# Two-layer transformer trunk: dilated and stick-breaking attention, convolutional gated feed-forward

A Trainium2 kernel in Tile, and a series of changes to it. Each change is traced through the code, then its result is given.

The kernel keeps activations transposed, features on partitions and 512 tokens on the free axis, and runs two layers of mixing and feed-forward. Most weight products split both operands into a high and a low F32R part and sum three TensorE products in PSUM; the gates, the query and key projections of the dilated attention and most `up` products use a Strassen scheme over operands that `b_ops` prepares. ScalarE rounds, copies and evaluates functions, VectorE subtracts and combines, GpSimd shares the additions, and DMA streams the weights into the "raw" tag, from which `wsplit` writes the "w" tiles. All SBUF and PSUM tiles come from tagged pools with fixed slot counts ("g", "v", "b", "x", "att", "acc" and others), and a new tile of a tag whose slots are all held waits until an older one has had its last reader. Data dependencies order the engines, and `tc.issue_after` adds a few queue-order edges.

## The inputs

The reference program's inputs, by name, type and shape:

~~~text
x: float32 [1, 512, 1024]
positions: int32 [1, 512]
norm_mix: float32 [2, 1024]
w_in: float32 [2, 1024, 5120]
b_gate: float32 [2, 2048]
w_proj_a: float32 [2, 256, 1024]
w_proj_b: float32 [2, 256, 1024]
w_out: float32 [2, 1024, 1024]
norm_ffn: float32 [2, 1024]
w_up: float32 [2, 1024, 5632]
conv_w: float32 [2, 3, 2816]
conv_b: float32 [2, 2816]
w_down: float32 [2, 2816, 1024]
norm_final: float32 [1024]
~~~

## The kernel

This version passes the check below.

~~~python
import math
from contextlib import ExitStack, nullcontext
import numpy as np
import concourse.bass as bass
import concourse.tile as tile
from concourse import mybir
from concourse._compat import with_exitstack
F32 = mybir.dt.float32
F32R = mybir.dt.float32r
BF16 = mybir.dt.bfloat16
I32 = mybir.dt.int32
AF = mybir.ActivationFunctionType
ALU = mybir.AluOpType
AX = mybir.AxisListType
PSUM = bass.MemoryType.PSUM
L = 2
T = 512
D = 1024
KD = 8
FF = 2816
MF = 22
EPS = 1e-5
NEG = -1e30
GROUPS = (4, 4, 4, 4, 3, 3)
ND = 3
V_CHUNKS = (6, 7, 8, 11)
NRING = 12
NG = 13
NVT = 6
NB = 32
NRAW = 5
H = (slice(0, 256), slice(256, 512))
LNEXP = "natural_log_exp_and_others"
MIX_ORDER = (("gate", 0), ("gate", 1), ("gate", 2), ("p", 0), ("gate", 3), ("p", 1), ("p", 2), ("p", 3))
CONVS = {0: (0, 1), 1: (2, 3, 4)}
RB_K = 4
SB_K = 4
SB_K0 = 3
SS_M, RB_M = 1, 7
NV = 120
MAGIC = 12582912.0
PI_LO = 3.1415925
C_ID, C_M0, C_M2, C_TRI, C_STR, C_INV, C_SGN = 0, 128, 384, 512, 640, 768, 769
C_N = 770
SHUF = [i + 8 if i % 16 < 8 else i - 8 for i in range(32)]
def ffn_order():
    out, prev, g0 = [], None, 0
    for n in GROUPS:
        for i in range(n):
            out.append(("up", g0, n, g0 + i))
            if prev:
                out += [("dn", *prev, c) for c in range(4 * i // n, 4 * (i + 1) // n)]
        prev, g0 = (g0, n), g0 + n
    return out + [("dn", *prev, c) for c in range(2)]
def weight_plan():
    plan = []
    c256 = lambda c: [(256 * c, 256 * c + 256)]
    for c in (9, 10, 11, 6, 0, 3, 7, 1, 4, 8, 2, 5):
        plan.append(("in", range(KD), c256(c)))
    for what, mp in MIX_ORDER:
        if what == "gate":
            plan.append(("in", range(KD), c256(12 + mp)))
            plan.append(("in", range(KD), c256(16 + mp)))
        else:
            plan.append(("p", range(4), c256(mp)))
    for c in range(4):
        plan.append(("out", range(KD), c256(c)))
    for what, g0, n, c in ffn_order():
        if what == "up":
            plan.append(("up", range(KD), [(128 * c, 128 * c + 128), (FF + 128 * c, FF + 128 * c + 128)]))
        elif g0 + n < MF:
            plan.append(("dn", range(g0, g0 + n), c256(c)))
        else:
            plan.append(("dn", range(g0, g0 + n), [(512 * c, 512 * c + 512)]))
    return plan
def plan_cols(p):
    return len(p[1]) * sum(b - a for a, b in p[2])
def shape_constants():
    c = np.zeros((128, C_N), np.float32)
    p = np.arange(128)[:, None]
    f = np.arange(128)[None, :]
    c[:, C_ID:C_ID + 128] = p == f
    c[:, C_M0:C_M0 + 128] = np.where(f >= p, 0.0, NEG)
    c[:, C_M0 + 128:C_M0 + 256] = np.where(f <= p, 0.0, NEG)
    c[:, C_M2:C_M2 + 128] = np.where((f <= p) & (p % 4 == f % 4), 0.0, NEG)
    c[:, C_TRI:C_TRI + 128] = np.where(p >= f, -1.0, 0.0)
    c[:, C_STR:C_STR + 128] = np.where(p < f, 0.0, NEG)
    inv = [float.fromhex(h) for h in ("0x1.0p+0", "0x1.8d275ep-3", "0x1.34119p-5", "0x1.ddee9cp-8",
                                      "0x1.72ba44p-10", "0x1.1f91fp-12", "0x1.be2188p-15", "0x1.5a0f4ep-17")]
    for r in range(128):
        c[r, C_INV] = inv[r % 8]
        c[r, C_SGN] = -1.0 if r % 16 < 8 else 1.0
    return c
@with_exitstack
def trunk(ctx: ExitStack, tc: tile.TileContext, xt_d, pos_d, cst_d, vec_d, w_d, out_d):
    nc = tc.nc
    V, S, G, PE = nc.vector, nc.scalar, nc.gpsimd, nc.tensor
    one = ctx.enter_context(tc.tile_pool(name="one", bufs=1))
    wp = ctx.enter_context(tc.tile_pool(name="wp", bufs=3))
    sp = ctx.enter_context(tc.tile_pool(name="sp", bufs=1))
    tp = ctx.enter_context(tc.tile_pool(name="tp", bufs=2))
    dp = ctx.enter_context(tc.tile_pool(name="dp", bufs=1, space=bass.MemoryType.DRAM))
    pa = ctx.enter_context(tc.tile_pool(name="pa", bufs=4, space=PSUM))
    pt = ctx.enter_context(tc.tile_pool(name="pt", bufs=4, space=PSUM))
    cnt = [0]
    def nm(s):
        cnt[0] += 1
        return f"{s}_{cnt[0]}"
    def slot(name, dt=F32):
        return sp.tile([128, 512], dt, tag="g", name=nm(name), bufs=NG)
    def vslot(name, dt=F32):
        return sp.tile([128, 512], dt, tag="v", name=nm(name), bufs=NVT)
    def vslot_r(name):
        return vslot(name, F32R)
    def bslot(name, dt=F32):
        return sp.tile([128, 512], dt, tag="b", name=nm(name), bufs=NB)
    def bslot_r(name):
        return bslot(name, F32R)
    def scratch(name, dt=F32):
        return temp(name, dt, bufs=4, tag="S")
    def temp(name, dt=F32, bufs=None, shape=(128, 512), tag=None):
        return tp.tile(list(shape), dt, tag=tag or name, name=nm(name), bufs=bufs)
    def acc():
        return pa.tile([128, 512], F32, tag="acc", name=nm("acc"))
    def att(name):
        return pt.tile([128, 512], F32, tag="att", name=nm(name))
    cst = one.tile([128, C_N], F32, name="cst")
    vec = one.tile([128, L * NV + 8], F32, name="vec")
    nc.scalar.dma_start(vec, vec_d)
    pre = S.preload_act_table_set(LNEXP)
    x_dram = dp.tile([128, KD, T], F32, name="x_dram")
    def x_tiles():
        return [sp.tile([128, 2, T], F32, tag="x", name=nm("x"), bufs=4) for _ in range(4)]
    xp = x_tiles()
    x = [xp[k // 2][:, k % 2] for k in range(KD)]
    nc.sync.dma_start(xp[0][:, 0], xt_d[:, 0])
    ident = cst[:, C_ID:C_ID + 128]
    ones = one.tile([128, 128], F32, name="ones")
    V.memset(ones, 1.0)
    eps_t = one.tile([128, 1], F32, name="eps_t")
    V.memset(eps_t, EPS)
    half_pi = one.tile([128, 1], F32, name="half_pi")
    V.memset(half_pi, math.pi / 2)
    Ct = one.tile([128, T], F32, name="Ct")
    St = one.tile([128, T], F32, name="St")
    def rope_tables(after):
        pf = temp("pf", tag="s1")
        V.tensor_copy(pf[0:1], pos[0:1])
        ps = att("pos")
        PE.matmul(ps, ones[0:1], pf[0:1], start=True, stop=True)
        ang = temp("t1", tag="s1")
        V.tensor_scalar(ang, ps, cst[:, C_INV:C_INV + 1], None, op0=ALU.mult)
        kf = temp("t2", tag="ss")
        V.tensor_scalar(kf, ang, 1.0 / (2 * math.pi), MAGIC, op0=ALU.mult, op1=ALU.add)
        V.tensor_scalar(kf, kf, -MAGIC, None, op0=ALU.add)
        c1 = 6.28125
        c2 = float(np.float32(np.round((2 * math.pi - c1) * 2.0 ** 20) / 2.0 ** 20))
        c3 = 2 * math.pi - c1 - c2
        for c in (c1, c2, c3):
            V.scalar_tensor_tensor(ang, kf, -c, ang, op0=ALU.mult, op1=ALU.add)
        V.tensor_scalar(ang, ang, PI_LO, -PI_LO, op0=ALU.min, op1=ALU.max)
        ab = temp("t3", tag="ss")
        with tc.issue_after(after):
            S.activation(ab, ang, AF.Abs)
        S.activation(St, ang, AF.Sin)
        last = S.activation(Ct, ab, AF.Sin, bias=half_pi, scale=-1.0)
        V.tensor_scalar(St, St, cst[:, C_SGN:C_SGN + 1], None, op0=ALU.mult)
        return preload(last)
    def nat(ap):
        return ap.rearrange("p (i r) -> p r i", r=4)
    def per(ap):
        return ap.rearrange("p (r i) -> p r i", r=4)
    def norm_split(k, gcol, st):
        h, lo = bslot_r("xh"), bslot_r("xl")
        g = vec[:, gcol + k:gcol + k + 1]
        S.activation(h, x[k], AF.Copy, scale=g)
        V.scalar_tensor_tensor(lo, x[k], g, h.bitcast(F32), op0=ALU.mult, op1=ALU.subtract)
        st["x", k] = (h, lo)
    def slot_r(name):
        return slot(name, F32R)
    def sq_sum(k, st):
        a = st.setdefault("a", [])
        if k < 2:
            a.append(scratch("sqa"))
            S.activation(a[k], x[k], AF.Square)
        else:
            q = temp("sq", tag="ta")
            S.activation(q, x[k], AF.Square)
            (V if k % 2 else G).tensor_tensor(a[k % 2], a[k % 2], q, ALU.add)
    def preload(after):
        with tc.issue_after(after.ins):
            return S.preload_act_table_set(LNEXP)
    last_nv = [None]
    def r_cols(sums, n, pre):
        ps = att("ss")
        for i, a in enumerate(sums):
            for c in range(n):
                PE.matmul(ps[:, c:c + 1], a[:, 128 * c:128 * c + 128], ones[:, 0:1], start=i + c == 0,
                          stop=i == len(sums) - 1, skip_group_check=True)
        v, y, t = (temp(w, shape=(128, 8))[:, :n] for w in ("nv", "ny", "nt"))
        last_nv[0] = V.tensor_scalar(v, ps[:, :n], 1.0 / D, EPS, op0=ALU.mult, op1=ALU.add)
        with tc.issue_after(pre.ins):
            S.activation(y, v, AF.Ln)
        S.activation(y, y, AF.Exp, scale=-0.5)
        V.scalar_tensor_tensor(t, y, -0.5, v, op0=ALU.mult, op1=ALU.mult)
        V.tensor_tensor(t, t, y, ALU.mult)
        V.scalar_tensor_tensor(y, t, 1.5, y, op0=ALU.add, op1=ALU.mult)
        return y
    last_row = [None]
    def r_rows(y, n):
        rp = att("rb")
        for b in range(n):
            last_row[0] = PE.transpose(rp[:, 128 * b:128 * b + 128], y[:, b:b + 1].to_broadcast([128, 128]), ident)
        return rp
    def rsq(st, pre):
        y = r_cols(st["a"], 4, pre)
        r = one.tile([128, T], F32, tag="rbc", name=nm("rbc"), bufs=1)
        rbc = S.activation(r, r_rows(y, 4), AF.Copy)
        return r, y, rbc
    wpos = [0]
    plan = weight_plan()
    offs = np.cumsum([0] + [plan_cols(p) for p in plan])
    def wraw(what, between=None):
        l, i = divmod(wpos[0], len(plan))
        wpos[0] += 1
        assert plan[i][0] == what
        n, out = plan_cols(plan[i]), []
        for c in range(0, n, 1024):
            e = min(n, c + 1024)
            raw = wp.tile([128, 1024], F32, tag="raw", name=nm("raw"), bufs=NRAW)
            o = int(offs[i]) + c
            if between and c == 0:
                nc.sync.dma_start(raw[:, :512], w_d[l, :, o:o + 512])
                between()
                nc.sync.dma_start(raw[:, 512:], w_d[l, :, o + 512:o + 1024])
            else:
                nc.sync.dma_start(raw[:, :e - c], w_d[l, :, o:o + e - c])
            out += [raw[:, a:min(a + 512, e - c)] for a in range(0, e - c, 512)]
        return out, len(plan[i][1])
    def wsplit(src, n=512):
        hi = wp.tile([128, 512], F32R, tag="w", name=nm("hi"), bufs=NRING)
        lo = wp.tile([128, 512], F32R, tag="w", name=nm("lo"), bufs=NRING)
        S.activation(hi[:, :n], src, AF.Copy)
        V.tensor_tensor(lo[:, :n], src, hi[:, :n].bitcast(F32), ALU.subtract)
        return hi, lo
    def wchunk(what, raw=None):
        raw, nk = raw or wraw(what)
        parts = [wsplit(a, a.shape[1]) for a in raw]
        def get(m, k):
            i = m * nk + k
            return [t[:, i % 4 * 128:i % 4 * 128 + 128] for t in parts[i // 4]]
        get.rows = lambda k: [t[:, k % 2 * 256:k % 2 * 256 + 256] for t in parts[k // 2]]
        return get
    def proj(ps, w, xs, m, k0=0, cols=slice(0, T), after=None):
        n = len(xs)
        ps = ps[:, cols]
        for k in range(n):
            h, lo = xs[k][0][:, cols], xs[k][1][:, cols]
            a, b = w(m, k0 + k)
            with tc.issue_after(after[0]) if after and k >= after[1] else nullcontext():
                PE.matmul(ps, a, h, start=k == 0, stop=False)
                PE.matmul(ps, a, lo, start=False, stop=False)
                last = PE.matmul(ps, b, h, start=False, stop=k == n - 1)
        return last
    def split(src, mk, name):
        h, lo = mk(name + "h"), mk(name + "l")
        S.activation(h, src, AF.Copy)
        V.tensor_tensor(lo, src, h.bitcast(F32), ALU.subtract)
        return h, lo
    def vproj(w, hv, perm, mk, rt=None):
        vv = []
        for half in range(2):
            ps = acc().rearrange("p (b c) -> p b c", b=2)
            vt = mk("v").rearrange("p (b c) -> p b c", b=2)
            for b2 in range(2):
                b = 2 * half + b2
                def tk(t):
                    if perm:
                        return nat(t)[:, b]
                    return t[:, b * 128:(b + 1) * 128]
                for k in range(KD):
                    h, lo = tk(hv[k][0]), tk(hv[k][1])
                    a, b_ = w.rows(k)
                    PE.matmul(ps[:, b2], h, a, start=k == 0, stop=False)
                    PE.matmul(ps[:, b2], lo, a, start=False, stop=False)
                    PE.matmul(ps[:, b2], h, b_, start=False, stop=k == KD - 1)
                S.activation(vt[:, b2], ps[:, b2], AF.Copy, scale=rt[:, b:b + 1] if rt is not None else 1.0)
            vv += [vt[:, 0], vt[:, 1]]
        return vv
    def rope(q, k, perm):
        v = nat if perm else lambda a: a
        p = per if perm else lambda a: a
        parts = [(16 * (4 * a + 2 * i + j), o[64 * j:64 * j + 16, i]) for a, o in enumerate((q, k)) for i in range(2)
                 for j in range(2)]
        o, t = temp("rot", tag="ta"), temp("t", tag="tb")
        for c, src in parts:
            nc.sync.dma_start(o[c:c + 16], src)
        V.stream_shuffle(t, o, SHUF)
        V.tensor_tensor(p(t), p(t), v(St), ALU.mult)
        V.tensor_tensor(p(o), p(o), v(Ct), ALU.mult)
        V.tensor_tensor(o, o, t, ALU.add)
        for c, dst in parts:
            nc.sync.dma_start(dst, o[c:c + 16])
    def b_ops(hk, BT, hv=None):
        def pair(n, k, src, dst, c):
            hi, lo = dst[0][:, c], dst[1][:, c]
            S.activation(hi, src, AF.Copy)
            V.tensor_tensor(lo, src, hi.bitcast(F32), ALU.subtract)
            if n:
                BT[n, k] = hi, lo
        def plain(k):
            t = bslot_r("Bh"), bslot_r("Bl")
            pair(None, k, hs[k], t, slice(0, T))
            for j in range(2):
                BT[f"{1 + k // 4}{j + 1}", k % 4] = [a[:, H[j]] for a in t]
            if hv is not None:
                hv.append(t)
        tu = [temp("T", tag="s1") for _ in range(2)]
        hs = []
        for k in range(KD):
            hs.append(hk(k))
            if hv is not None:
                plain(k)
            elif k < 4:
                if k % 2 == 0:
                    t = bslot_r("Bh"), bslot_r("Bl")
                pair("11", k, hs[k][:, H[0]], t, H[k % 2])
        q = {(i, j, k): hs[4 * i + k][:, H[j]] for i in range(2) for j in range(2) for k in range(4)}
        yield
        for n, d, a, b in (("1", (0, 0), (0, 1), (0, 0)), ("2", None, (1, 1), (0, 0)), ("3", (0, 1), (1, 1), (0, 1)),
                           ("4", None, (1, 0), None)):
            if n == "4" and hv is None:
                for k in range(4, KD):
                    plain(k)
            for k in range(4):
                if k % 2 == 0:
                    t = bslot_r("Bh"), bslot_r("Bl")
                t2 = tu[k // 2][:, H[k % 2]]
                o = q[(*d, k)] if d else t2
                G.tensor_tensor(o, q[(*a, k)], q[(*b, k)] if b else t2, ALU.subtract)
                pair(n, k, o, t, H[k % 2])
            if n in ("2", "3"):
                yield
        yield
    def sprod(ps, w, BT, n, start):
        a, b = w
        for k in range(4):
            hi, lo = BT[n, k]
            c = slice(128 * k, 128 * k + 128)
            PE.matmul(ps, a[:, c], hi, start=start and k == 0, stop=False, skip_group_check=True)
            PE.matmul(ps, a[:, c], lo, start=False, stop=False, skip_group_check=True)
            PE.matmul(ps, b[:, c], hi, start=False, stop=k == 3, skip_group_check=True)
    def strassen(raw, BT, out, v=lambda a: a):
        a11, a12, a21, a22 = raw
        X, Y, Z, W = (acc()[:, 0:256] for _ in range(4))
        S1 = temp("ss")
        s1 = temp("s1")
        p1, U2 = s1[:, H[0]], s1[:, H[1]]
        G.tensor_tensor(S1, a21, a22, ALU.add)
        sprod(X, wsplit(a11), BT, "11", True)
        S.activation(p1, X, AF.Copy)
        G.tensor_tensor(a21, a11, a21, ALU.subtract)
        V.tensor_tensor(a11, S1, a11, ALU.subtract)
        sprod(Y, wsplit(a11), BT, "2", True)
        V.tensor_tensor(U2, Y, p1, ALU.add)
        sprod(Z, wsplit(S1), BT, "1", True)
        V.tensor_tensor(p1, Z, U2, ALU.add)
        sprod(W, wsplit(a21), BT, "3", True)
        V.tensor_tensor(out(1, 1), v(W), v(p1), ALU.add)
        sprod(X, wsplit(a12), BT, "21", False)
        S.activation(out(0, 0), v(X), AF.Copy)
        G.tensor_tensor(a11, a12, a11, ALU.subtract)
        sprod(Z, wsplit(a11), BT, "22", False)
        V.tensor_tensor(out(0, 1), v(Z), v(U2), ALU.add)
        sprod(W, wsplit(a22), BT, "4", False)
        V.tensor_tensor(out(1, 0), v(W), v(U2), ALU.add)
    def bc(ap, n):
        return ap[:, None, :].to_broadcast([128, n, ap.shape[1]])
    def dil_unit(q, k, vv, us, kbs, mask, mst, dst, num):
        nu, nb = len(us), len(kbs) // len(us)
        W, n = nb * 128, 2 * nu
        u0 = us[0]
        nps = att("num").rearrange("p (n t) -> p n t", n=4)
        pTs = []
        pss = [att("qk") for _ in range(2)]
        for i in range(n):
            u, k0 = us[i // 2], kbs[i // 2 * nb] * 128
            for j in range(2):
                rows = slice(64 * j, 64 * j + 64)
                PE.matmul(pss[j][:, i * W:(i + 1) * W], q[rows, i % 2, u * 128:(u + 1) * 128], k[rows, i % 2, k0:k0 + W],
                          start=True, stop=True)
        for j in range(2):
            sc = scratch("sc")
            scv = sc[:, :n * W].rearrange("p (n w) -> p n w", n=n)
            V.scalar_tensor_tensor(scv, pss[j][:, :n * W].rearrange("p (n w) -> p n w", n=n), 0.125, bc(mask, n),
                                   op0=ALU.mult, op1=ALU.add)
            mj = mst[:, u0:u0 + nu, j::2]
            V.tensor_reduce(mj, scv.rearrange("p (a i) w -> p a i w", i=2), AX.X, ALU.max)
            ng = temp("ng", shape=(128, 4))
            V.tensor_scalar(ng[:, :n].rearrange("p (a i) -> p a i", i=2), mj, -1.0, None, op0=ALU.mult)
            ptp = att("pt").rearrange("p (n t) -> p n t", n=4)
            for i in range(n):
                S.activation(scv[:, i], scv[:, i], AF.Exp, bias=ng[:, i:i + 1],
                             accum_out=dst[:, us[i // 2], 2 * (i % 2) + j:2 * (i % 2) + j + 1])
                for b in range(nb):
                    PE.transpose(ptp[:, i * nb + b], scv[:, i, b * 128:(b + 1) * 128], ident)
            pT = temp("pT", shape=(128, 514), bufs=3, tag="au")[:, 0:512].rearrange("p (n t) -> p n t", n=4)
            S.activation(pT[:, :n * nb], ptp[:, :n * nb], AF.Copy)
            pTs.append(pT)
        for i in range(n):
            for b in range(nb):
                for j in range(2):
                    h = 2 * (i % 2) + j
                    PE.matmul(nps[64 * j:64 * j + 64, i], vv[kbs[i // 2 * nb + b]][:, h * 64:(h + 1) * 64],
                              pTs[j][:, i * nb + b], start=b == 0, stop=b == nb - 1, skip_group_check=True)
        for pr in range(2):
            S.activation(num[pr][:, u0 * 128:(u0 + nu) * 128].rearrange("p (a t) -> p a t", a=nu), nps[:, pr:n:2],
                         AF.Copy)
    def sb_pair(q, k, vv, pr):
        pv = att("pv")
        R = [None, None]
        Rs = [None, None]
        for i in (3, 2, 1, 0):
            n = T - 128 * i
            zs = []
            for j in range(2):
                r0 = 64 * j
                z = att("z")[:, :n]
                PE.matmul(z, k[pr][r0:r0 + 64, i * 128:(i + 1) * 128], q[pr][r0:r0 + 64, i * 128:], start=True,
                          stop=False, skip_group_check=True)
                zs.append(z)
            for j in range(2):
                PE.matmul(zs[j][:, :128], id_b, str_b, start=False, stop=False, skip_group_check=True)
            As = []
            for j in range(2):
                z = zs[j]
                e = temp("e", tag="ta")[:, :n]
                S.activation(e, z, AF.Abs)
                S.activation(e, e, AF.Exp, scale=-1.0)
                S.activation(e, e, AF.Ln, bias=1.0)
                s = scratch("sp")[:, :n]
                V.scalar_tensor_tensor(s, z, 0.0, e, op0=ALU.max, op1=ALU.add)
                sh, sl = slot_r("sh")[:, :n], slot_r("sl")[:, :n]
                S.activation(sh, s, AF.Copy)
                V.tensor_tensor(sl, s, sh.bitcast(F32), ALU.subtract)
                PE.matmul(z, tri, sh, start=False, stop=False, skip_group_check=True)
                PE.matmul(z, tri, sl, start=False, stop=i == 3, skip_group_check=True)
                if i < 3:
                    rh, rl = R[j]
                    PE.matmul(z[:, 128:], neg1, rh, start=False, stop=False, skip_group_check=True)
                    PE.matmul(z[:, 128:], neg1, rl, start=False, stop=True, skip_group_check=True)
                a = temp("A", tag="tb")[:, :n]
                S.activation(a, z, AF.Exp)
                As.append(a)
                if i == 3:
                    R[j] = (sh, sl)
                elif i:
                    G.tensor_tensor(s[:, 128:], s[:, 128:], Rs[j], ALU.add)
                    rh = temp("rh", F32R, shape=(128, 514), bufs=3, tag="au")[:, :n]
                    rl = slot_r("rl")[:, :n]
                    S.activation(rh, s, AF.Copy)
                    V.tensor_tensor(rl, s, rh.bitcast(F32), ALU.subtract)
                    R[j] = (rh, rl)
                Rs[j] = s
            for j in range(2):
                h = 2 * pr + j
                PE.matmul(pv[64 * j:64 * j + 64, i * 128:], vv[i][:, h * 64:(h + 1) * 64], As[j],
                          start=i == 3, stop=i == 0, skip_group_check=True)
        return split(pv, slot_r, "yb")
    vcol = lambda l: l * NV
    st = {}
    first = wraw("in", lambda: nc.sync.dma_start(xp[0][:, 1], xt_d[:, 1]))
    for k in range(2, KD, 2):
        nc.sync.dma_start(xp[k // 2], xt_d[:, k:k + 2])
    nc.sync.dma_start(cst, cst_d)
    pos = temp("pos", I32, tag="ss")
    nc.sync.dma_start(pos[0:1], pos_d)
    for k in range(KD):
        norm_split(k, vcol(0), st)
        sq_sum(k, st)
    tri = one.tile([128, 128], F32R, name="tri")
    V.tensor_copy(tri, cst[:, C_TRI:C_TRI + 128])
    neg1 = one.tile([128, 128], F32R, name="neg1")
    V.tensor_scalar(neg1, ones, -1.0, None, op0=ALU.mult)
    id_b = one.tile([128, 128], BF16, name="id_b")
    V.tensor_copy(id_b, ident)
    str_b = one.tile([128, 128], BF16, name="str_b")
    V.tensor_copy(str_b, cst[:, C_STR:C_STR + 128])
    def final_out(j, rp, tiles):
        for i in tiles:
            o = slot("o").rearrange("p (k t) -> p k t", k=2)
            V.tensor_tensor(o, xp[i][:, :, H[j]], rp[:, None, :].to_broadcast([128, 2, 256]), ALU.mult)
            (nc.sync if i % 2 else nc.scalar).dma_start(out_d[:, 2 * i:2 * i + 2, H[j]], o)
    for l in range(L):
        b0 = vcol(l)
        c_ffn, c_bg, c_cw, c_cb = b0 + 8, b0 + 16, b0 + 32, b0 + 98
        xs = [st["x", k] for k in range(KD)]
        r, rt, rbc = rsq(st, pre)
        def sb_qk(sc, late):
            nonlocal first
            w = wchunk("in", first)
            first = None
            o = []
            for m in range(2):
                ps = acc()
                proj(ps, w, xs, m, after=(last_row[0].ins, 0 if m else SB_K if l else SB_K0) if late else None)
                t = slot("sbq")
                V.scalar_tensor_tensor(t, ps, sc, r, op0=ALU.mult, op1=ALU.mult)
                o.append(t)
            return o
        q = sb_qk(0.125, False)
        kk = sb_qk(1.0, True)
        vv = vproj(wchunk("in"), xs, False, vslot, rt)
        if l == 0:
            rope_tables(rbc.ins)
        yb = [sb_pair(q, kk, vv, pr) for pr in range(2)]
        def hx(k):
            V.scalar_tensor_tensor(x[k], x[k], vec[:, b0 + k:b0 + k + 1], r, op0=ALU.mult, op1=ALU.mult)
            return x[k]
        BT, hv = {}, []
        for _ in b_ops(hx, BT, hv):
            pass
        gv, gqk = {}, {}
        def group_v(g):
            gv[g] = vproj(wchunk("in"), hv, g > 0, vslot)
        def group_qk(g, i):
            perm = g > 0
            o = sp.tile([128, 2, T], F32, tag="x", name=nm("qk"), bufs=4)
            if perm:
                strassen(wraw("in")[0], BT, lambda i, j: per(o[:, i])[:, :, 64 * j:64 * j + 64], nat)
            else:
                strassen(wraw("in")[0], BT, lambda i, j: o[:, i, H[j]])
            gqk[g, i] = o
            if i:
                rope(gqk[g, 0], o, perm)
        mst, dst = ([temp(f"{n}{g}", shape=(128, 4, 4)) for g in range(3)] for n in ("mst", "dst"))
        num = [[slot("num") for _ in range(2)] for _ in range(3)]
        tri_m = cst[:, C_M0 + 128:C_M0 + 256]
        def units(g, us):
            a = (gqk[g, 0], gqk[g, 1], gv[g])
            o = (mst[g], dst[g], num[g])
            if g:
                dil_unit(*a, us, us, cst[:, C_M2:C_M2 + 128] if g == 2 else tri_m, *o)
            else:
                for u in us:
                    dil_unit(*a, (u,), (u - 1, u) if u else (0,), cst[:, C_M0:C_M0 + 256] if u else tri_m, *o)
        group_v(0)
        group_qk(0, 0)
        group_qk(0, 1)
        for g in range(3):
            if g < 2:
                group_v(g + 1)
            units(g, (0, 1))
            if g < 2:
                group_qk(g + 1, 0)
            units(g, (2, 3))
            if g < 2:
                group_qk(g + 1, 1)
        ml = temp("ml", shape=(128, 3, 2, 16))
        for g in range(3):
            dflat, mflat = dst[g].rearrange("p a b -> p (a b)"), mst[g].rearrange("p a b -> p (a b)")
            ld = temp("ld", shape=(128, 16))
            S.activation(ld, dflat, AF.Ln)
            V.tensor_copy(ml[:, g, 0], mflat)
            V.tensor_tensor(ml[:, g, 1], mflat, ld, ALU.add)
        m0 = temp("m0", shape=(128, 4, 2, 4))
        for j in range(2):
            V.tensor_copy(m0[:, :, j], ml[:, 0, j].rearrange("p (b h) -> p b h", b=4))
        ps = att("tr0")
        for b in range(4):
            PE.transpose(ps[0:8, b * 128:(b + 1) * 128], m0[:, b].rearrange("p a b -> p (a b)"), ident)
        rows = scratch("rows")
        V.tensor_copy(per(rows[0:8]), nat(ps[0:8]))
        ps = att("tr1")
        for u in range(4):
            PE.transpose(ps[:, u * 8:(u + 1) * 8], rows[0:8, u * 128:(u + 1) * 128], ident[0:8, 0:8])
        for j in range(2):
            V.tensor_copy(ml[:, 0, j].rearrange("p (b h) -> p b h", b=4),
                          ps[:, :32].rearrange("p (b j h) -> p b j h", b=4, j=2)[:, :, j])
        mx = temp("mx", shape=(128, 16))
        V.tensor_tensor(mx, ml[:, 0, 1], ml[:, 1, 1], ALU.max)
        V.tensor_tensor(mx, mx, ml[:, 2, 1], ALU.max)
        ex = temp("ex", shape=(128, 3, 2, 16))
        mxb = mx[:, None, :].to_broadcast([128, 6, 16])
        V.tensor_tensor(ex.rearrange("p g j n -> p (g j) n"), ml.rearrange("p g j n -> p (g j) n"), mxb, ALU.subtract)
        last_exp = S.activation(ex, ex, AF.Exp)
        sm = temp("sm", shape=(128, 16))
        V.tensor_tensor(sm, ex[:, 0, 1], ex[:, 1, 1], ALU.add)
        V.tensor_tensor(sm, sm, ex[:, 2, 1], ALU.add)
        V.reciprocal(sm, sm)
        V.tensor_tensor(ex[:, :, 0], ex[:, :, 0], sm[:, None, :].to_broadcast([128, 3, 16]), ALU.mult)
        uu = {}
        for pr in range(2):
            for g in (1, 2, 0):
                e = scratch("uu")
                u4 = ex[:, g, 0].rearrange("p (u h) -> p u h", h=4)[:, :, 2 * pr:2 * pr + 2]
                u4 = u4[:, :, :, None].to_broadcast([128, 4, 2, 64])
                ev = e.rearrange("p (u h c) -> p u h c", u=4, h=2)
                if g == 2:
                    S.activation(ev, u4, AF.Copy)
                else:
                    V.tensor_copy(ev, u4)
                uu[g, pr] = e
        ya = []
        for pr in range(2):
            a = slot("ya")
            for g in (1, 2, 0):
                ps = att("ub")
                for u in range(4):
                    PE.transpose(ps[:, u * 128:(u + 1) * 128], uu[g, pr][:, u * 128:(u + 1) * 128], ident)
                n = num[g][pr]
                if g == 1:
                    V.tensor_tensor(a, ps, n, ALU.mult)
                else:
                    t = temp("t0", tag="ta")
                    if g == 2:
                        V.tensor_tensor(t, ps, n, ALU.mult)
                        V.tensor_tensor(a, a, t, ALU.add)
                    else:
                        V.tensor_tensor(per(t), per(ps), nat(n), ALU.mult)
                        b_ = temp("t1", tag="tb")
                        V.tensor_tensor(nat(b_), per(a), per(t), ALU.add)
            ya.append(split(b_, slot_r, "ya"))
        gts, mixed = {}, []
        def gates(mp):
            if mp in (1, 2):
                o = [sp.tile([128, 2, T], F32, tag="x", name=nm("gp"), bufs=4) for _ in range(2)]
                gt = [o[i // 2][:, i % 2] for i in range(4)]
            else:
                gt = [(slot if mp == 3 else vslot)("gp") for _ in range(4)]
            for br in range(2):
                strassen(wraw("in")[0], BT, lambda i, j: gt[2 * br + i][:, H[j]])
                for j in range(2):
                    t = gt[2 * br + j]
                    c = c_bg + 8 * br + 2 * mp + j
                    with tc.issue_after(last_exp.ins):
                        last = S.activation(t, t, AF.Sigmoid, bias=vec[:, c:c + 1])
            gts[mp] = gt
            return last
        def merge(mp):
            w, gt = wchunk("p"), gts[mp]
            for j in range(2):
                for br, y in enumerate((ya, yb)):
                    ps = att("yp")
                    proj(ps, w, y, j, k0=2 * br)
                    V.tensor_tensor(gt[2 * br + j], ps, gt[2 * br + j], ALU.mult)
                V.tensor_tensor(gt[j], gt[j], gt[2 + j], ALU.add)
                mixed.append(split(gt[j], bslot_r, "mx"))
        for what, mp in MIX_ORDER:
            if what == "gate":
                last_act = gates(mp)
            else:
                merge(mp)
            if (what, mp) == ("gate", 2):
                xp = x_tiles()
                for i in range(4):
                    nc.sync.dma_start(xp[i], (x_dram if l else xt_d)[:, 2 * i:2 * i + 2])
                    x[2 * i:2 * i + 2] = [xp[i][:, 0], xp[i][:, 1]]
        st = {}
        pre = preload(last_act)
        for m in range(KD):
            if m % 2 == 0:
                w = wchunk("out")
            ps = acc()
            proj(ps, w, mixed, m % 2)
            V.tensor_tensor(x[m], ps, x[m], ALU.add)
            norm_split(m, c_ffn, st)
            sq_sum(m, st)
        xs = [st["x", k] for k in range(KD)]
        r, rt, rbc = rsq(st, pre)
        BT = {}
        def hk(k):
            h = (vslot if k < NVT else slot)("h")
            V.scalar_tensor_tensor(h, x[k], vec[:, c_ffn + k:c_ffn + k + 1], r, op0=ALU.mult, op1=ALU.mult)
            return h
        stage = b_ops(hk, BT)
        ups = {}
        def up(m):
            au = temp("au", shape=(128, 514), bufs=3)
            G.memset(au[:, 0:2], 0.0)
            if m < ND:
                gt = scratch("gt")
                w = wchunk("up")
                for j, (o, ps) in enumerate(((au[:, 2:514], acc()), (gt, acc()))):
                    proj(ps, w, xs, j, after=(last_row[0].ins, 0 if m else RB_K) if m + j and m < 2 else None)
                    V.tensor_tensor(o, ps, r, ALU.mult)
            else:
                gt = temp("gt", tag="tb")
                strassen(wraw("up")[0], BT, lambda i, j: gt[:, H[j]] if i else au[:, 2 + 256 * j:258 + 256 * j])
            ups[m] = au, gt
        def conv(m):
            au, gt = ups[m]
            cw = [vec[:, c_cw + 22 * j + m:c_cw + 22 * j + m + 1] for j in range(3)]
            cv = temp("cv", tag="ta")
            S.activation(cv, au[:, 2:514], AF.Identity, scale=cw[2], bias=vec[:, c_cb + m:c_cb + m + 1])
            V.scalar_tensor_tensor(cv, au[:, 1:513], cw[1], cv, op0=ALU.mult, op1=ALU.add)
            V.scalar_tensor_tensor(cv, au[:, 0:512], cw[0], cv, op0=ALU.mult, op1=ALU.add)
            last = S.activation(cv, cv, AF.Silu)
            V.tensor_tensor(gt, gt, cv, ALU.mult)
            gs[m] = split(gt, vslot_r if m % 4 == 3 else slot_r, "g")
            return last
        st, gs = {}, {}
        for what, g0, n, c in ffn_order():
            if what == "up":
                if c < ND:
                    next(stage)
                up(c)
                if c == ND - 1:
                    for _ in stage:
                        pass
                elif c >= ND:
                    for m in CONVS.get(c - ND, (c,)):
                        last_act = conv(m)
                continue
            ys = [gs[m] for m in range(g0, g0 + n)]
            if g0 + n < MF:
                w = wchunk("dn")
                for j in range(2):
                    m = 2 * c + j
                    ps = att("dn")
                    proj(ps, w, ys, j)
                    V.tensor_tensor(x[m], ps, x[m], ALU.add)
                continue
            if c == 0:
                pre = preload(last_act)
                ws = []
            ws.append(wchunk("dn"))
            if l + 1 < L:
                for m in range(4 * c, 4 * c + 4):
                    ps = att("dn")
                    proj(ps, ws[c], ys, m % 4)
                    V.tensor_tensor(x[m], ps, x[m], ALU.add)
                    if m % 2:
                        nc.scalar.dma_start(x_dram[:, m - 1:m + 1], xp[m // 2])
                    norm_split(m, vcol(l + 1), st)
                    sq_sum(m, st)
            elif c == 1:
                g = L * NV
                for j in range(2):
                    sums = []
                    for m in range(KD):
                        ps, xm = att("dn"), x[m][:, H[j]]
                        last = proj(ps, ws[m // 4], ys, m % 4, cols=H[j])
                        V.tensor_tensor(xm, ps[:, H[j]], xm, ALU.add)
                        q = (scratch("sqa") if m == 0 else temp("sq", tag="ta"))[:, 0:256]
                        S.activation(q, xm, AF.Square)
                        S.activation(xm, xm, AF.Copy, scale=vec[:, g + m:g + m + 1])
                        if m in (0, KD - 1):
                            sums.append(q)
                        else:
                            (G if m in (2, 4) else V).tensor_tensor(sums[0], sums[0], q, ALU.add)
                        if j and m in (SS_M, RB_M):
                            with tc.issue_after(last.ins):
                                if m == SS_M:
                                    y = r_cols(prev, 2, pre)
                                else:
                                    rp = r_rows(y, 2)[:, 0:256]
                                    final_out(0, rp, range(2))
                    prev = sums
                y = r_cols(sums, 2, pre)
                with tc.issue_after(last_nv[0].ins):
                    final_out(0, rp, (2, 3))
                final_out(1, r_rows(y, 2)[:, 0:256], range(4))
def kernel(x, positions, norm_mix, w_in, b_gate, w_proj_a, w_proj_b, w_out, norm_ffn, w_up, conv_w, conv_b, w_down,
           norm_final):
    import concourse.bacc as _bacc
    import concourse.tile as _tile
    from concourse import mybir as _mybir
    from concourse.bass_utils import run_bass_kernel_spmd as _run
    A = np.asarray
    con = np.ascontiguousarray
    cols = lambda a: A(a).reshape(-1, 128).T
    vec = np.concatenate(
        [b for l in range(L) for b in (cols(A(norm_mix)[l]), cols(A(norm_ffn)[l]), cols(A(b_gate)[l]),
                                       cols(A(conv_w)[l]), cols(A(conv_b)[l]))] + [cols(norm_final)], axis=1)
    mats = {"in": A(w_in), "p": np.concatenate([A(w_proj_a), A(w_proj_b)], axis=1), "out": A(w_out), "up": A(w_up),
            "dn": A(w_down)}
    def chunk(name, ks, rng):
        w = mats[name].reshape(L, -1, 128, mats[name].shape[2])[:, ks.start:ks.stop]
        w = np.concatenate([w[..., a:b] for a, b in rng], axis=3)
        if name == "in" and rng[0][0] // 256 in V_CHUNKS:
            return w.transpose(0, 2, 1, 3).reshape(L, 128, -1)
        w = w.reshape(L, len(ks), 128, -1, 128)
        return w.transpose(0, 2, 3, 1, 4).reshape(L, 128, -1)
    arrays = {
        "xt": con(A(x).reshape(T, KD, 128).transpose(2, 1, 0)),
        "pos": con(A(positions).reshape(1, T)),
        "cst": shape_constants(),
        "vec": con(vec),
        "w": con(np.concatenate([chunk(*p) for p in weight_plan()], axis=2)),
    }
    nc = _bacc.Bacc("TRN2", target_bir_lowering=False, num_devices=1)
    args = [nc.dram_tensor(f"in_{n}_dram", a.shape, _mybir.dt.from_np(a.dtype), kind="ExternalInput").ap()
            for n, a in arrays.items()]
    out = nc.dram_tensor("out_0_dram", (128, KD, T), F32, kind="ExternalOutput").ap()
    with _tile.TileContext(nc, schedule_with_timeline_sim=True) as tc:
        trunk(tc, *args, out)
    r = _run(nc, [{f"in_{n}_dram": a for n, a in arrays.items()}], core_ids=[0])
    return con(r.results[0]["out_0_dram"].transpose(2, 1, 0)).reshape(1, T, D)
~~~

## The check

Each version is built for the chip and then run in the instruction-level simulator with its race detector on. The run must end, and the outputs must be finite and agree with the reference within bounds. A version can fail by a data race (a PSUM bank conflict among them), a semaphore race, a deadlock, NaN or inf, wrong values, a read of memory that it has not written, or a refusal by the build. The simulator fills memory that was never written with NaN and refuses most reads of bytes that still belong to an earlier tile. Tile gives a tile its slot at its first write; tiles of one tag take their slots in the order in which the code first writes them, while other ready work may be reordered; a deadlock over slots is found when the kernel is built.

## Change 1, to the kernel above

~~~diff
--- before.py
+++ after.py
@@ -25,7 +25,7 @@
 ND = 3
 V_CHUNKS = (6, 7, 8, 11)
 NRING = 12
-NG = 13
+NG = 12
 NVT = 6
 NB = 32
 NRAW = 5
~~~

The change lowers `NG` from 13 to 12, so the tag "g" that `slot` and `slot_r` share has one slot fewer. Two things are to be checked: whether the `yb` and `ya` splits plus the four `gp` tiles of `gates(3)` fit together in 12 slots, and whether the `gs` splits of two adjacent feed-forward groups fit in 12 while the earlier group's "dn" products still read theirs.

The two `split(pv, slot_r, "yb")` calls and the two `split(b_, slot_r, "ya")` calls write 8 "g" tiles, and `merge(3)` reads them last. The `num` tiles and each `a` are read for the last time before the `split(b_, ...)` that follows them. `gates(3)` adds four `gp` tiles, so 8 + 4 = 12. The merges take new tiles of "raw", "w", "att" and "b" and none of "g", so no holder waits for a thirteenth. Earlier, `sb_pair` holds 4 `sbq`, 4 tiles of `i` = 3 and three of `i` = 2, `j` = 0, which is 11. The next `sh` is the twelfth, and its `sl` follows once the `neg1` products of `j` = 0 have read the oldest pair; those need nothing later.

`conv(m)` uses `slot_r` unless `m % 4 == 3`. A group of four, or 16 to 18, puts 6 tiles in "g"; 19 to 21 put 4. `ffn_order` finishes the earlier group's four "dn" chunks after the new group's last "up", so the peak is 6 + 6 = 12. Those products need no later "g" tile, and then free 6.

Verdict: it passes the check.

Result: the version passed the check.

## Change 2, on top of change 1

~~~diff
--- before.py
+++ after.py
@@ -207,6 +207,7 @@
         V.scalar_tensor_tensor(y, t, 1.5, y, op0=ALU.add, op1=ALU.mult)
         return y
     last_row = [None]
+    last_b = []
     def r_rows(y, n):
         rp = att("rb")
         for b in range(n):
@@ -305,7 +306,7 @@
         def pair(n, k, src, dst, c):
             hi, lo = dst[0][:, c], dst[1][:, c]
             S.activation(hi, src, AF.Copy)
-            V.tensor_tensor(lo, src, hi.bitcast(F32), ALU.subtract)
+            last_b.append(V.tensor_tensor(lo, src, hi.bitcast(F32), ALU.subtract))
             if n:
                 BT[n, k] = hi, lo
         def plain(k):
@@ -693,7 +694,8 @@
             cw = [vec[:, c_cw + 22 * j + m:c_cw + 22 * j + m + 1] for j in range(3)]
             cv = temp("cv", tag="ta")
             S.activation(cv, au[:, 2:514], AF.Identity, scale=cw[2], bias=vec[:, c_cb + m:c_cb + m + 1])
-            V.scalar_tensor_tensor(cv, au[:, 1:513], cw[1], cv, op0=ALU.mult, op1=ALU.add)
+            with tc.issue_after(last_b[-1].ins) if m < ND else nullcontext():
+                V.scalar_tensor_tensor(cv, au[:, 1:513], cw[1], cv, op0=ALU.mult, op1=ALU.add)
             V.scalar_tensor_tensor(cv, au[:, 0:512], cw[0], cv, op0=ALU.mult, op1=ALU.add)
             last = S.activation(cv, cv, AF.Silu)
             V.tensor_tensor(gt, gt, cv, ALU.mult)
~~~

The change records every `lo` subtraction of `pair` in `last_b` and queues the first Vector tap of `conv(m)`, for `m < ND`, behind the newest one. Two things are to be checked: whether `last_b[-1]` can issue without needing a slot that only `conv` frees, and whether `last_b[-1]`, when `conv` is traced, is an instruction of the current layer's exhausted `b_ops` on the Vector engine.

When the first three convolutions are traced, the newest entry is the subtraction of `pair("4", 3, ...)`. Its `lo` tile got its slot at `k` = 2, and its source is a half of `tu`. Before stage "4", tag "b" holds 16 `xs` tiles and 16 operand tiles, 4 for "11" and 12 for "1" to "3", which fill its 32 slots. The 12 tiles of stage "4" need `xs` tiles freed, and the dense products of `up(0)` to `up(2)` free them. These three calls fill the 3 "au" slots and 3 of the 4 "S" slots, and their "acc" tiles are drained with `r`. No convolution is needed for that. The fourth `au` waits for `conv(0)`, but stage "4" does not use it, nor the "ta" slots that `cv` holds.

At `c == ND - 1`, `for _ in stage` exhausts the generator. `CONVS` runs 0 and 1 at `c` = 3 and 2 at `c` = 4, and nothing between calls `pair`. The entry therefore belongs to this layer's feed-forward `b_ops`. It and the tap are both `V` instructions, so the edge points back along one queue.

Verdict: it passes the check.

Result: the version passed the check.

## Change 3, on top of change 2

~~~diff
--- before.py
+++ after.py
@@ -23,6 +23,8 @@
 NEG = -1e30
 GROUPS = (4, 4, 4, 4, 3, 3)
 ND = 3
+B_N = 0
+B_M = 3
 V_CHUNKS = (6, 7, 8, 11)
 NRING = 12
 NG = 12
@@ -33,9 +35,9 @@
 LNEXP = "natural_log_exp_and_others"
 MIX_ORDER = (("gate", 0), ("gate", 1), ("gate", 2), ("p", 0), ("gate", 3), ("p", 1), ("p", 2), ("p", 3))
 CONVS = {0: (0, 1), 1: (2, 3, 4)}
-RB_K = 4
+RB_K = 5
 SB_K = 4
-SB_K0 = 3
+SB_K0 = 5
 SS_M, RB_M = 1, 7
 NV = 120
 MAGIC = 12582912.0
@@ -427,8 +429,9 @@
             for j in range(2):
                 r0 = 64 * j
                 z = att("z")[:, :n]
-                PE.matmul(z, k[pr][r0:r0 + 64, i * 128:(i + 1) * 128], q[pr][r0:r0 + 64, i * 128:], start=True,
-                          stop=False, skip_group_check=True)
+                for a, b in ((0, 0), (0, 1), (1, 0)):
+                    PE.matmul(z, k[pr][a][r0:r0 + 64, i * 128:(i + 1) * 128], q[pr][b][r0:r0 + 64, i * 128:],
+                              start=a + b == 0, stop=False, skip_group_check=True)
                 zs.append(z)
             for j in range(2):
                 PE.matmul(zs[j][:, :128], id_b, str_b, start=False, stop=False, skip_group_check=True)
@@ -505,9 +508,9 @@
             for m in range(2):
                 ps = acc()
                 proj(ps, w, xs, m, after=(last_row[0].ins, 0 if m else SB_K if l else SB_K0) if late else None)
-                t = slot("sbq")
+                t = temp("sbq", tag="ta")
                 V.scalar_tensor_tensor(t, ps, sc, r, op0=ALU.mult, op1=ALU.mult)
-                o.append(t)
+                o.append(split(t, vslot_r, "sbq"))
             return o
         q = sb_qk(0.125, False)
         kk = sb_qk(1.0, True)
@@ -694,7 +697,7 @@
             cw = [vec[:, c_cw + 22 * j + m:c_cw + 22 * j + m + 1] for j in range(3)]
             cv = temp("cv", tag="ta")
             S.activation(cv, au[:, 2:514], AF.Identity, scale=cw[2], bias=vec[:, c_cb + m:c_cb + m + 1])
-            with tc.issue_after(last_b[-1].ins) if m < ND else nullcontext():
+            with tc.issue_after(last_b[-1 - B_N].ins) if m < B_M else nullcontext():
                 V.scalar_tensor_tensor(cv, au[:, 1:513], cw[1], cv, op0=ALU.mult, op1=ALU.add)
             V.scalar_tensor_tensor(cv, au[:, 0:512], cw[0], cv, op0=ALU.mult, op1=ALU.add)
             last = S.activation(cv, cv, AF.Silu)
~~~

The change splits each `sbq` tile into a high and low pair from `vslot_r`, forms `z` from three products, raises `RB_K` and `SB_K0` to 5, and names two constants. Two things are to be checked: whether the eight `sbq` tiles and the `vv` tiles fit the `NVT` slots of tag "v" until `sb_pair` reads them, and whether the three products accumulate in `z` under a single `start`.

`split(t, vslot_r, "sbq")` writes two "v" tiles per product. `sb_qk(0.125, False)` writes 4 and the first product of `sb_qk(1.0, True)` writes 2, which fills `NVT = 6`. The high part of `k[1]` is the seventh.

After their `split`, only `sb_pair` reads these tiles. The pair of `q[1]` is read with `pr` = 1, beside `k[1]`, which is the blocked tile itself. The pairs of `q[0]` and `k[0]` are read by the `z` products of every `i` down to 0. The products of `i` = 3 can run, but the matmul into `pv` that ends that step reads `vv[3]`. The `vv` tiles are "v" tiles first written after `sbq`, so they queue behind the seventh. `pv` comes before the `z` tiles of `i` = 2 in tag "att", so those are not written, and `q[0]` and `k[0]` keep their four slots. All six holders wait on the tile that waits for them.

Only (0, 0) has `start` true in `z`, and the other two products add over the same columns, so the second place is sound. The circle over "v" stops the build.

Verdict: it deadlocks.

Result: the version deadlocked.

~~~text
DeadlockException: Deadlock detected!
Tile sbqh_70_348 (needed by I-350, InstActivation from kernel.py::270) is waiting for a slot of tag 'v' of pool 'sp' (bufs=6); all of that tag's slots are held by sbqh_48_235, sbqh_52_266, sbqh_66_317, sbql_49_236, sbql_53_267, sbql_67_318.
Tile Bh_227_931 (needed by I-934, InstActivation from kernel.py::310) is waiting for a slot of tag 'b' of pool 'sp' (bufs=32); all of that tag's slots are held by Bh_211_892, Bh_213_897, Bh_215_902, Bh_217_907, Bh_219_912, Bh_221_917, Bh_223_922, Bh_225_927, Bl_212_893, Bl_214_898, Bl_216_903, Bl_218_908, Bl_220_913, Bl_222_918, Bl_224_923, Bl_226_928, xh_11_111, xh_14_117, xh_17_124, xh_20_131, xh_23_138, xh_26_145, xh_29_152, xh_8_105, xl_12_112, xl_15_118, xl_18_125, xl_21_132, xl_24_139, xl_27_146, xl_30_153, xl_9_106.
[cut]
~~~

## Change 4, on top of change 2

~~~diff
--- before.py
+++ after.py
@@ -23,9 +23,11 @@
 NEG = -1e30
 GROUPS = (4, 4, 4, 4, 3, 3)
 ND = 3
+B_N = 0
+B_M = 3
 V_CHUNKS = (6, 7, 8, 11)
 NRING = 12
-NG = 12
+NG = 13
 NVT = 6
 NB = 32
 NRAW = 5
@@ -33,7 +35,7 @@
 LNEXP = "natural_log_exp_and_others"
 MIX_ORDER = (("gate", 0), ("gate", 1), ("gate", 2), ("p", 0), ("gate", 3), ("p", 1), ("p", 2), ("p", 3))
 CONVS = {0: (0, 1), 1: (2, 3, 4)}
-RB_K = 4
+RB_K = 5
 SB_K = 4
 SB_K0 = 3
 SS_M, RB_M = 1, 7
@@ -427,8 +429,9 @@
             for j in range(2):
                 r0 = 64 * j
                 z = att("z")[:, :n]
-                PE.matmul(z, k[pr][r0:r0 + 64, i * 128:(i + 1) * 128], q[pr][r0:r0 + 64, i * 128:], start=True,
-                          stop=False, skip_group_check=True)
+                for a, b in ((0, 0), (0, 1), (1, 0)):
+                    PE.matmul(z, k[pr][a][r0:r0 + 64, i * 128:(i + 1) * 128], q[pr][b][r0:r0 + 64, i * 128:],
+                              start=a + b == 0, stop=False, skip_group_check=True)
                 zs.append(z)
             for j in range(2):
                 PE.matmul(zs[j][:, :128], id_b, str_b, start=False, stop=False, skip_group_check=True)
@@ -505,9 +508,9 @@
             for m in range(2):
                 ps = acc()
                 proj(ps, w, xs, m, after=(last_row[0].ins, 0 if m else SB_K if l else SB_K0) if late else None)
-                t = slot("sbq")
+                t = temp("sbq", tag="ta")
                 V.scalar_tensor_tensor(t, ps, sc, r, op0=ALU.mult, op1=ALU.mult)
-                o.append(t)
+                o.append(split(t, slot_r, "sbq"))
             return o
         q = sb_qk(0.125, False)
         kk = sb_qk(1.0, True)
~~~

The change splits each `sbq` tile into a `slot_r` pair, forms `z` from three products, sets `NG` to 13 and `RB_K` to 5, and adds two unread constants. Two things are to be checked: whether the three products accumulate in `z` under a single `start`, and whether eight `sbq` tiles plus the `sh`, `sl` and `rl` tiles of `sb_pair` can each get a "g" slot among 13.

The loop over (0, 0), (0, 1), (1, 0) sets `start` only when `a + b == 0`. All three products write the same `[:, :n]` of one bank-sized "att" tile, so the later two add to the first. That place holds.

The eight `sbq` tiles take 8 "g" slots. Those of `pr` = 1 wait for the second `sb_pair`; those of `pr` = 0 are read down to `i` = 0. Step `i` = 3 adds `sh` and `sl` for two `j`: 12. At `i` = 2, `j` = 0, `sh` is the thirteenth and `sl` finds no slot.

That `sh` is still read by the subtraction that writes `sl`. `R[0]` is read by the `neg1` matmuls, which follow `PE.matmul(z, tri, sl, ...)` on the same `z`. `R[1]` is read at `j` = 1, behind `sh` and `sl` tiles later in tag order. The `sbq` of `pr` = 0 need further `z` tiles, yet "att" holds `pv`, both `z` of `i` = 2 and one of `i` = 1, and a `z` is freed only after its `sl` product and the `Exp`. No holder can release, so the build deadlocks before any `rl`.

Verdict: it deadlocks.

Result: the version deadlocked.

~~~text
DeadlockException: Deadlock detected!
Tile z_121_594 (needed by I-595, InstMatmult from kernel.py::433) is waiting for a slot of tag 'att' of pool 'pt' (bufs=4); all of that tag's slots are held by pv_91_495, z_104_536, z_105_540, z_120_590.
Tile sl_109_553 (needed by I-555, InstTensorTensor from kernel.py::449) is waiting for a slot of tag 'g' of pool 'sp' (bufs=13); all of that tag's slots are held by sbqh_48_235, sbqh_52_266, sbqh_66_317, sbqh_70_348, sbql_49_236, sbql_53_267, sbql_67_318, sbql_71_349, sh_101_526, sh_108_552, sh_96_512, sl_102_527, sl_97_513.
Tile sp_123_604 (needed by I-605, InstTensorScalarPtr from kernel.py::446) is waiting for a slot of tag 'S' of pool 'tp' (bufs=4); all of that tag's slots are held by sp_100_524, sp_107_550, sp_114_571, sp_95_510.
[cut]
~~~

## Change 5, on top of change 2

~~~diff
--- before.py
+++ after.py
@@ -26,14 +26,14 @@
 V_CHUNKS = (6, 7, 8, 11)
 NRING = 12
 NG = 12
-NVT = 6
+NVT = 7
 NB = 32
 NRAW = 5
 H = (slice(0, 256), slice(256, 512))
 LNEXP = "natural_log_exp_and_others"
 MIX_ORDER = (("gate", 0), ("gate", 1), ("gate", 2), ("p", 0), ("gate", 3), ("p", 1), ("p", 2), ("p", 3))
 CONVS = {0: (0, 1), 1: (2, 3, 4)}
-RB_K = 4
+RB_K = 5
 SB_K = 4
 SB_K0 = 3
 SS_M, RB_M = 1, 7
~~~

The change raises `NVT` from 6 to 7, which also moves one more `h` tile of `hk` from `slot` to `vslot`, and raises `RB_K` to 5. Two things are to be checked: whether the seven `h` tiles get their "v" slots from earlier users and are freed before `conv(3)` writes its `vslot_r` split, and whether SBUF holds seven "v" tiles beside twelve "g" tiles.

The earlier "v" users of a layer are the `vv` tiles, two tiles for each of the three `gv`, and four `gp` tiles of `gates(0)`. An `h` tile is computed from `r`, which needs the squares of all eight `x[m]`, and each of these needs every `mixed` pair. The merges behind `mixed` have by then read `gp`, and `ya` and `yb` have consumed the value tiles, so all seven slots are free. `h[0]` to `h[3]` are last read in stage "3" of `b_ops`, `h[4]` to `h[6]` in `plain` and stage "4". The 16 operand tiles up to stage "3" fit beside the 16 `xs` tiles in the 32 "b" slots, and the slots of stage "4" come from `xs`, freed by the dense products of `up(0)` to `up(2)`. None of this needs `conv(3)`, so its two tiles follow once `h` tiles are released.

Seven "v" tiles take 14,336 bytes per partition and twelve "g" tiles 24,576. With "b" and "x" that is 120,832; `wp` adds 45,056, `tp` 34,016 and `one` 12,352, for 212,256. The Trainium skill's SBUF page gives about 208 KiB usable, 212,992. `RB_K` only lets one step that reads no `r` issue earlier.

Verdict: it passes the check.

Result: the version passed the check.

## Change 6, on top of change 2

~~~diff
--- before.py
+++ after.py
@@ -23,17 +23,19 @@
 NEG = -1e30
 GROUPS = (4, 4, 4, 4, 3, 3)
 ND = 3
+B_N = 0
+B_M = 3
 V_CHUNKS = (6, 7, 8, 11)
 NRING = 12
 NG = 12
-NVT = 6
+NVT = 7
 NB = 32
 NRAW = 5
 H = (slice(0, 256), slice(256, 512))
 LNEXP = "natural_log_exp_and_others"
 MIX_ORDER = (("gate", 0), ("gate", 1), ("gate", 2), ("p", 0), ("gate", 3), ("p", 1), ("p", 2), ("p", 3))
 CONVS = {0: (0, 1), 1: (2, 3, 4)}
-RB_K = 4
+RB_K = 5
 SB_K = 4
 SB_K0 = 3
 SS_M, RB_M = 1, 7
@@ -427,8 +429,9 @@
             for j in range(2):
                 r0 = 64 * j
                 z = att("z")[:, :n]
-                PE.matmul(z, k[pr][r0:r0 + 64, i * 128:(i + 1) * 128], q[pr][r0:r0 + 64, i * 128:], start=True,
-                          stop=False, skip_group_check=True)
+                for a, b in ((0, 0), (0, 1), (1, 0)):
+                    PE.matmul(z, k[pr][a][r0:r0 + 64, i * 128:(i + 1) * 128], q[pr][b][r0:r0 + 64, i * 128:],
+                              start=a + b == 0, stop=False, skip_group_check=True)
                 zs.append(z)
             for j in range(2):
                 PE.matmul(zs[j][:, :128], id_b, str_b, start=False, stop=False, skip_group_check=True)
@@ -505,9 +508,9 @@
             for m in range(2):
                 ps = acc()
                 proj(ps, w, xs, m, after=(last_row[0].ins, 0 if m else SB_K if l else SB_K0) if late else None)
-                t = slot("sbq")
+                t = temp("sbq", tag="ta")
                 V.scalar_tensor_tensor(t, ps, sc, r, op0=ALU.mult, op1=ALU.mult)
-                o.append(t)
+                o.append(split(t, slot_r, "sbq"))
             return o
         q = sb_qk(0.125, False)
         kk = sb_qk(1.0, True)
@@ -694,7 +697,7 @@
             cw = [vec[:, c_cw + 22 * j + m:c_cw + 22 * j + m + 1] for j in range(3)]
             cv = temp("cv", tag="ta")
             S.activation(cv, au[:, 2:514], AF.Identity, scale=cw[2], bias=vec[:, c_cb + m:c_cb + m + 1])
-            with tc.issue_after(last_b[-1].ins) if m < ND else nullcontext():
+            with tc.issue_after(last_b[-1 - B_N].ins) if m < B_M else nullcontext():
                 V.scalar_tensor_tensor(cv, au[:, 1:513], cw[1], cv, op0=ALU.mult, op1=ALU.add)
             V.scalar_tensor_tensor(cv, au[:, 0:512], cw[0], cv, op0=ALU.mult, op1=ALU.add)
             last = S.activation(cv, cv, AF.Silu)
~~~

The change splits each `sbq` tile into a `slot_r` pair, forms `z` from three products, raises `NVT` to 7 and `RB_K` to 5, and names two constants. Two things are to be checked: whether eight `sbq` tiles leave `sb_pair` enough of the 12 "g" slots for two successive `i` steps of `sh` and `sl`, and whether the three products accumulate in `z` under a single `start`.

`split(t, slot_r, "sbq")` runs four times, twice for `q` and twice for `kk`, and takes 8 of the 12 "g" slots. The tiles of `pr` = 1 are last read in the second `sb_pair`; those of `pr` = 0 are read until `i` = 0. Step `i` = 3 writes `sh` and `sl` for both `j` and keeps them as `R`: 8 + 4 = 12. The next "g" tile is `sh` of `i` = 2, `j` = 0.

`R[0]` is released by the `neg1` matmuls of that same step. They add into `z[:, 128:]` after `PE.matmul(z, tri, sh, ...)`, which reads the tile that has no slot. `R[1]` is released at `j` = 1, after tiles that come later in the tag. The `sbq` of `pr` = 0 need the `z` of `i` = 1 and 0. Tag "att" has four slots: `pv`, two `z` of `i` = 2 that cannot reach their `Exp`, and one `z` of `i` = 1. The other `z` waits, so nothing frees a "g" slot.

In `z` only (0, 0) starts the sum and the others add to it, so that place holds. The slots of "g" deadlock the build.

Verdict: it deadlocks.

Result: the version deadlocked.

~~~text
DeadlockException: Deadlock detected!
Tile z_121_594 (needed by I-595, InstMatmult from kernel.py::433) is waiting for a slot of tag 'att' of pool 'pt' (bufs=4); all of that tag's slots are held by pv_91_495, z_104_536, z_105_540, z_120_590.
Tile sh_108_552 (needed by I-554, InstActivation from kernel.py::448) is waiting for a slot of tag 'g' of pool 'sp' (bufs=12); all of that tag's slots are held by sbqh_48_235, sbqh_52_266, sbqh_66_317, sbqh_70_348, sbql_49_236, sbql_53_267, sbql_67_318, sbql_71_349, sh_101_526, sh_96_512, sl_102_527, sl_97_513.
Tile sp_123_604 (needed by I-605, InstTensorScalarPtr from kernel.py::446) is waiting for a slot of tag 'S' of pool 'tp' (bufs=4); all of that tag's slots are held by sp_100_524, sp_107_550, sp_114_571, sp_95_510.
[cut]
~~~
